# A change to a kernel

A Trainium2 kernel in raw Bass. Each change is traced through the code before it is run; then its result is given, and at the end why.

## The inputs

From the reference program:

~~~python
D_MODEL = 1024
BATCH = 1
SEQ = 512
DEPTH = 2
GRID_W = 64
CTX_LEN = 256
EXPAND = 2
D_INNER = EXPAND * D_MODEL
HG_HEAD_DIM = 128
HG_HEADS = D_INNER // HG_HEAD_DIM
HG_STREAMS = 5
FT_GROUPS = 8
FT_GROUP_DIM = D_INNER // FT_GROUPS
CHUNK = 64
N_MIXERS = 2
N_HGRN = (DEPTH + 1) // 2
N_FOURIER = DEPTH // 2
EPS = 1e-6
DEPTH_2 = 1
N_META = 16
D_RNN = 1024
N_RNN_HEADS = 4
RNN_HEAD_DIM = D_RNN // N_RNN_HEADS
RNN_CONV_WIDTH = 4
RG_LRU_C = 8.0
D_CONV = 1024
CONV_WIDTH = 31
D_FF = 2816
FFN_RESIDUAL_WEIGHT = 0.5
IN_SIZES = (D_RNN, D_RNN, D_CONV, D_CONV, D_MODEL, D_MODEL)
IN_TOTAL = sum(IN_SIZES)
IN_SPLITS = tuple(int(v) for v in np.cumsum(IN_SIZES)[:-1])
_drawn_inputs = setup_inputs
def setup_inputs(seed=0):
    out = dict(first_inputs(seed))
    for name, value in second_inputs(seed + 1).items():
        if name != "x":
            out[name + "_2"] = value
    return out
def setup_inputs(seed=0):
    import zlib
    import numpy as np
    out = dict(_drawn_inputs(seed))
    spreads = {}
    factors = {'ctx': 7.924,
     'c_ctx': 8.0,
     'ada_b': 4.779,
     'norm_g': 3.14,
     'hg_lb_logits': 6.511,
     'hg_norm_g': 4.358,
     'ffn1_norm_2': 6.461,
     'mix_norm_2': 6.388,
     'b_in_2': 9.824,
     'rnn_conv_b_2': 12.127,
     'rg_b_a_2': 61.123,
     'rg_b_x_2': 49.451,
     'conv_dw_b_2': 64.0,
     'conv_ln_g_2': 61.368,
     'conv_ln_b_2': 200.0,
     'conv_b_proj_2': 200.0,
     'ffn2_norm_2': 21.987,
     'final_norm_2': 21.067}
    for name, (base, spread) in spreads.items():
        noise = np.random.default_rng([zlib.crc32(name.encode()), seed]).standard_normal(out[name].shape)
        drawn = base * np.exp(spread * noise) if base else spread * noise
        out[name] = __import__('jax').numpy.asarray(drawn.astype(out[name].dtype))
    for name, factor in factors.items():
        out[name] = (out[name] * factor).astype(out[name].dtype)
    return out
~~~

## The kernel

This version passes the check below. Parts that the changes do not touch are left out, as marked.

~~~python
from contextlib import ExitStack
import numpy as np
import concourse.bass as bass
from concourse import mybir
F32 = mybir.dt.float32
F32R = mybir.dt.float32r
I32 = mybir.dt.int32
ALU = mybir.AluOpType
ACT = mybir.ActivationFunctionType
ds = bass.ds
P = 128
D = 1024
KD = D // P
# ... lines 14 to 22 left out
META = 16
TM = META + T
# ... lines 25 to 33 left out
BLK = KD * P
BF = 258
_sizes = [("c", 2 * KD), ("ada_b0", 16), ("gate_b", 16), ("ada_b1", 16), ("norm_g0", KD), ("norm_g1", KD),
          ("lb", 2 * 2 * HEADS), ("hg_g", 1), ("final_g", KD), ("ffn1_g", KD), ("mix_g", KD),
          ("b_in", 48), ("rw", RW * KD), ("rb", KD), ("b_a", KD), ("b_x", KD), ("lam", KD),
          ("dw", DW * KD), ("dwb", KD), ("ln_g", KD), ("ln_b", KD), ("cpb", KD), ("ffn2_g", KD),
          ("out_g", KD)]
VEC = {}
_at = 0
for _n, _s in _sizes:
# ... lines 44 to 50 stand in the diff
class Own:
    def __init__(self, eng, sem):
        self.eng, self.sem, self.base, self.i, self.per, self.n = eng, sem, 0, 0, 0, 0
    def mark(self, instruction):
        instruction.then_inc(self.sem, 1)
        self.n += 1
    def wait(self, lag=0):
        self.eng.wait_ge(self.sem, self.i * self.per + self.base + self.n - lag)
    def link(self, instruction):
        self.mark(instruction)
        self.wait()
# ... lines 62 to 71 left out
    def take(self, name, shape, dt=F32):
        size = int(np.prod(shape[1:])) * 4
        tensor = self.nc.alloc_sbuf_tensor_at(name, shape, dt, offset=self.at)
        self.at += (size + 31) // 32 * 32
        return tensor
# ... lines 77 to 80 left out
def program(nc, wts, ada_in, gate_in, x_in, ctx_in, meta_in, vec_in, mask_in, ident_in, dft_in, chan_in, out):
    nblocks = wts.shape[0]
    with ExitStack() as top:
# ... lines 84 to 86 left out
        w_raw = g.take("w_raw", [P, 2, BLK])
        w_hi = g.take("w_hi", [P, 2, BLK], F32R)
        w_lo = g.take("w_lo", [P, 2, BLK], F32R)
        vec = g.take("vec", [P, NVEC])
        ones_d = g.take("ones_d", [P, P])
        ones_h = g.take("ones_h", [P, P])
        ident = g.take("ident", [P, P])
        eps = g.take("eps", [P, 1])
        zero = g.take("zero", [P, 1])
        tiny = g.take("tiny", [P, 1])
        unused = g.take("unused", [P, 1])
        ada0 = g.take("ada0", [P, 16, 2])
        ada1 = g.take("ada1", [P, 16, 2])
# ... lines 100 to 107 stand in the diff
        x0 = r.take("x0", [P, KD, T])
        xc = r.take("xc", [P, KD, TC])
        st_sum, st_sq = r.take("st_sum", [P, 2, T]), r.take("st_sq", [P, T])
        st_tmp, st_tmpc = r.take("st_tmp", [P, 2, T]), r.take("st_tmpc", [P, 3, TC])
        r_tail = r.over()
        r = g.over()
        y_hi = r.take("y_hi", [P, HEADS, T], F32R)
        y_lo = r.take("y_lo", [P, HEADS, T], F32R)
        h = r.over()
        h_hi, h_lo = h.take("h_hi", [P, KD, T], F32R), h.take("h_lo", [P, KD, T], F32R)
# ... lines 118 to 122 left out
        z_st = h.take("z_st", [P, T])
        z_cur = h.take("z_cur", [P, T])
        Q = h.take("Q", [P, 2, T])
        K = h.take("K", [P, 2, TA])
        ksum = h.take("ksum", [P, T])
        f_tree = h.take("f_tree", [P, 2, TA])
        V = h.take("V", [P, AT, P])
        KT = h.take("KT", [P, 4, P])
        ST = h.take("ST", [P, TT, P])
        states = h.take("states", [P, 5, 2, P])
# ... lines 133 to 138 stand in the diff
        x1 = f.take("x1", [P, KD, T])
        n1 = {k: f.take(f"n1_{k}", [P, 2 if k == "tmp" else 1, T]) for k in ("sum", "sq", "tmp")}
        g_hi, g_lo = f.take("g_hi", [P, KD, T], F32R), f.take("g_lo", [P, KD, T], F32R)
        F_hi = f.take("F_hi", [P, TT, T], F32R)
        F_lo = f.take("F_lo", [P, TT, T], F32R)
        C_hi = f.take("C_hi", [P, 2, 2, 2, P], F32R)
        C_lo = f.take("C_lo", [P, 2, 2, 2, P], F32R)
        raw = f.over()
        F_raw, C_raw = raw.take("F_raw", [P, TT, T]), raw.take("C_raw", [P, 2, 2, 2, P])
        u_st, zf_st = f.take("u_st", [P, 2, T]), f.take("zf_st", [P, 2, T])
# ... lines 149 to 178 left out
        ps = top.enter_context(nc.psum_tensor("ps", [P, 8, T], F32))
        w_loaded = [sem(f"w_loaded{s}") for s in range(2)]
        hi_ready = [sem(f"hi_ready{s}") for s in range(2)]
        lo_ready = [sem(f"lo_ready{s}") for s in range(2)]
        w_used = [sem(f"w_used{s}") for s in range(2)]
# ... lines 184 to 192 left out
        gate_loaded, gate_used = sem("gate_loaded"), sem("gate_used")
        consts_set = sem("consts_set")
        small = {e: sem(f"small_{e}") for e in ("act", "dve")}
        own_s = {e: sem(f"own_{e}") for e in ("act", "dve")}
        ada_done, ada_copied = sem("ada_done"), sem("ada_copied")
        acc_free = sem("acc_free")
# ... lines 199 to 204 left out
        def residual_sems(tag):
            return {k: sem(f"{tag}_{k}") for k in ("res", "sq", "add")}
        def norm_sems(tag):
            return {k: sem(f"{tag}_{k}") for k in ("sum", "mean", "root", "tmp", "hi", "lo")}
# ... lines 209 to 215 left out
        for f_ in ("f1", "f2"):
            sems = {k: sem(f"{f_}_{k}") for k in ("gate", "up", "hi", "lo")}
            ffn |= {f"{f_}{c}": (sems, n_ * 8) for n_, c in enumerate("abc")}
# ... lines 219 to 225 left out
        def col(name, j, n=1):
            return vec[:, ds(VEC[name] + j, n)]
        def row(t, j):
            return t[:, j] if isinstance(j, int) else t[:, ds(j, 1)].rearrange("p a n -> p (a n)")
        def rate(j):
            return rgc[:, 6:8].rearrange("p a k -> p (a k)")[:, ds(j, 1)]
        class Stream:
# ... lines 233 to 239 left out
            def slot(self, k):
                return k % 2, self.i * (self.per // 2) + (self.base // 2 + k // 2)
            def wait_done(self, eng, k):
                s, use = self.slot(k)
                eng.wait_ge(w_used[s], use + 2)
        block = top.enter_context(nc.Block())
        @block.sync
        def _(sp):
            sp.dma_start(vec[:], vec_in).then_inc(vec_in_s, 16)
            sp.dma_start(x0[:], x_in).then_inc(x_in_s, 16)
            for n, (dst, a, b_) in enumerate(ADA_LOADS):
                sp.dma_start(dst, ada_in[a:b_].rearrange("b p n -> p b n")).then_inc(ada_loaded[n], 16)
            with sp.Fori(0, nblocks // 2) as i:
                for s in range(2):
                    sp.wait_ge(lo_ready[s], i + 1)
                    sp.dma_start(w_raw[:, s], wts[ds(i * 2 + s, 1)].rearrange("a p n -> p (a n)")
                                 ).then_inc(w_loaded[s], 16)
        @block.gpsimd
        def _(pool):
# ... lines 259 to 261 left out
            with pool.Fori(0, HEADS) as i:
                pool.wait_ge(gate_used, i + 1)
                pool.dma_start(gate_raw[:], gate_in[ds(i, 1)].rearrange("a p n -> p (a n)")
                               ).then_inc(gate_loaded, 16)
            pool.wait_ge(w_used[1], 3 * HEADS + 1)
# ... lines 267 to 276 left out
        def _(pe):
# ... lines 278 to 283 left out
            def three(outs, whi, wlo, xhi, xlo, start, stop):
                for n, (w, x) in enumerate(((whi, xhi), (whi, xlo), (wlo, xhi))):
# ... lines 286 to 289 left out
            def take(k):
                s, use = st.slot(k)
                pe.wait_ge(lo_ready[s], use + 2)
                return s
            def tiles(s, outs, xs, ks, start, stop, first=0):
                for n, k in enumerate(ks):
                    c = slice((first + n) * P, (first + n + 1) * P)
                    last = three(outs, w_hi[:, s, c], w_lo[:, s, c], *xs(k),
                                 start=start and n == 0, stop=stop and n == len(ks) - 1)
                return last
            def whole(hi, lo, a=0, b=T):
                return lambda k: ([hi[:, k, a:b]], [lo[:, k, a:b]])
# ... lines 302 to 306 left out
            def mean(N, n, src):
                pe.wait_ge(N["sum"], 1)
                if n == TM:
                    for q in range(2):
                        last = nc.tensor.matmul(ps[:, 6 + q, 0:HALF], ones_d[:], src[:, q * HALF:(q + 1) * HALF],
                                                start=True, stop=True)
                else:
                    last = nc.tensor.matmul(ps[:, 6, 0:n], ones_d[:], src[:, 0:n], start=True, stop=True)
                last.then_inc(N["mean"], 1)
            def tile_cols(t):
                return slice(t * P, (t + 1) * P)
# ... lines 318 to 324 stand in the diff
                pe.wait_ge(ada_loaded[n], 16)
                for k in range(KD):
                    last = nc.tensor.matmul(ps[0:2, n], csil[:, k], raw_[:, :, k * P:(k + 1) * P],
                                            start=k == 0, stop=k == KD - 1)
                last.then_inc(ada_part, 1)
            pe.wait_ge(ident_in_s, 16)
            pe.wait_ge(ada_copied, 1)
            for m_ in range(16):
                last = nc.tensor.transpose(ps[:, 7, 2 * m_:2 * m_ + 2], ada_row[:, m_ // 4, tile_cols(m_ % 4)],
                                           ident[0:2, 0:2])
# ... lines 335 to 346 left out
            def pe_head(i, j):
                def free(k):
                    pe.wait_ge(acc_free, i * 6 + (k + 1))
                def begin_output(k, part):
                    xs = whole(y_hi, y_lo)
                    if part == "a":
                        s = take(k)
                        pe.wait_ge(acc_free, HEADS * 6 + 2)
                        tiles(s, [ps[:, k]], xs, range(4), True, False)
                    elif part == "b":
                        tiles(k % 2, [ps[:, k]], xs, range(4, 8), False, False, 4).then_inc(w_used[k % 2], 1)
                def project(k, part):
# ... lines 359 to 363 left out
                    if part == "a":
                        s = take(k)
                        free(k)
                        xs = whole(h_hi, h_lo)
                        tiles(s, [ps[:, a]], as_cut(N0, xs) if j is None and k == 0 else xs, range(4), True, False)
                    elif part == "b":
                        xs = whole(h_hi, h_lo)
                        last = tiles(k % 2, [ps[:, a]], as_cut(N0, xs) if j is None and k == 0 else xs,
                                     range(4, 8), False, True, 4)
                        if k in (0, 4):
                            last.then_inc(w_used[k % 2], 1)
                    elif part == "c":
                        xs = whole(hc_hi, hc_lo, 0, TC)
                        tiles(k % 2, [ps[:, c, 0:TC]], as_cut(N0C, xs) if j is None and k == 1 else xs,
                              range(8), True, True
# ... lines 379 to 392 stand in the diff
                    pe.wait_ge(act_scan, (j + 1) * ACT_SCAN + n)
                def turn_v(ts):
                    if j is None:
                        return
                    if len(ts) == TT:
                        pe.wait_ge(acc_free, j * 6 + 6)
                    else:
                        act(1)
                    for n, t in enumerate(ts):
                        last = nc.tensor.transpose(ps[:, 6, tile(n)], v_st[:, tile(t)], ident[:])
# ... lines 403 to 427 left out
                def turn_k(g_):
# ... lines 429 to 432 left out
                    for x, (n, d) in enumerate(steps(g_)):
                        last = nc.tensor.transpose(ps[:, 6, tile(x)], K[:, d, tile(ORDER[d][n])], ident[:])
                    last.then_inc(pe_scan, 1)
                def outer(g_):
# ... lines 437 to 440 left out
                    for x, (n, d) in enumerate(steps(g_)):
# ... lines 442 to 454 left out
                def norm():
# ... lines 456 to 458 left out
                    nc.tensor.matmul(ps[:, 5], ones_h[:], osq[:], start=True, stop=True).then_inc(pe_scan, 1)
# ... lines 460 to 475 left out
            def residual(R, trips, nb, xs, n, nk=KD, done=0):
                with pe.Fori(0, trips) as i:
                    st.enter(i, 2 * nb)
                    for a in range(2):
                        o = bank2(2 * a) if n == TM else [ps[:, 2 * a]]
                        for q in range(nb):
# ... lines 482 to 484 left out
                            tiles(s, o, xs, range(q * KD, q * KD + nk), q == 0, q == nb - 1
                                  ).then_inc(w_used[s], 1)
                st.leave(trips)
            st.enter(0, EARLY)
            for k in range(EARLY):
                s = take(k)
                tiles(s, [ps[:, k]], as_cut({"lo": y_cut}, whole(y_hi, y_lo)), range(8, 16), False, True
                      ).then_inc(w_used[s], 1)
            st.leave(1)
            residual(RC, (KD - EARLY) // 2, 2, whole(y_hi, y_lo), T, done=EARLY)
            mean(N1, T, n1["sum"][:, 0])
            def pe_group(i, j):
                def project(k):
# ... lines 498 to 501 left out
                    xs = whole(g_hi, g_lo)
                    tiles(s, [ps[:, k % 2]], as_cut(N1, xs) if j is None and k == 0 else xs, range(8), True, True
                          ).then_inc(w_used[s], 1)
# ... lines 505 to 544 left out
            residual(RF, KD // 2, 2, whole(y_hi, y_lo), T)
# ... lines 546 to 552 left out
            def feed_forward(tags, N, last_tag, n):
                inner = halved(n_hi, n_lo) if n == TM else whole(n_hi, n_lo, META, TM)
                xs = as_cut(N, inner)
                hs = halved(hid_hi, hid_lo) if n == TM else whole(hid_hi, hid_lo, META, TM)
                for tag, count in zip(tags, FF_GROUPS):
                    S, before = ffn[tag]
                    with pe.Fori(0, count) as i:
                        st.enter(i, 2)
                        for k, reader in ((0, "gate"), (1, "up")):
# ... lines 562 to 566 left out
                            tiles(s, o, xs if k == 0 else inner, range(KD), True, True).then_inc(w_used[s], 1)
# ... lines 568 to 575 left out
            with pe.Fori(0, KD // 2) as i:
                st.enter(i, 14)
                for k in range(14):
                    s = take(k)
                    if k in WIDE:
                        p_ = WIDE.index(k)
                        pe.wait_ge(mx_acc, i * 14 + 3 + (WIDE[p_ - 2] if p_ > 1 else WIDE[p_ - 2] - 14))
                        xs = halved(n_hi, n_lo) if k < 6 else whole(n_hi, n_lo, META, TM)
                        o = bank2(2 * (p_ % 2)) if k < 6 else [ps[:, 2 * (p_ % 2)]]
                        tiles(s, o, xs if k else as_cut(NMIX, xs), range(KD), True, True).then_inc(w_used[s], 1)
                        continue
# ... lines 587 to 590 left out
                    for m_ in range(2):
                        last = tiles(s, bank2(4 + 2 * m_), halved(xr_hi, xr_lo), range(2), True, True, 2 * m_)
                    last.then_inc(w_used[s], 1)
# ... lines 594 to 596 left out
            residual(YA, 2, 1, whole(a_hi, a_lo), T)
# ... lines 598 to 602 left out
            residual(YA, 1, 1, whole(a_hi, a_lo), T, done=4)
# ... lines 604 to 607 left out
            residual(YA, 1, 1, whole(a_hi, a_lo), T, done=6)
            residual(YA, KD // 2, 1, as_cut({"lo": ln_lo}, whole(n_hi, n_lo)), T, done=8)
            pe.wait_ge(YA["res"], 2 * KD + 2)
            residual(RM, KD // 2, 1, as_cut({"lo": mg_lo_s}, whole(mg_hi, mg_lo)), T)
# ... lines 612 to 616 left out
        def _(act):
# ... lines 618 to 625 left out
            def cut(k):
                s, use = st.slot(k)
                act.wait_ge(w_loaded[s], use * 16 + 16)
                act.wait_ge(w_used[s], use + 1)
                run(w_hi[:, s], w_raw[:, s], ACT.Copy).then_inc(hi_ready[s], 1)
            def after(k):
                st.wait_done(act, k)
                cut(k + 2)
            def fetch_root():
                run(unused[:], eps[:], ACT.Sqrt)
            def root(N, acc, rt_):
                act.wait_ge(N["mean"], 1)
                run(rt_, acc, ACT.Sqrt, bias=eps[:]).then_inc(N["root"], 1)
            def norm_hi(N, hi, tmp, shift):
                for k in range(KD):
                    act.wait_ge(N["tmp"], k + 1)
                    run(hi(k), tmp(k), ACT.Identity, bias=shift(k)).then_inc(N["hi"], 1)
            def squares(R, src, sq):
                for k in range(KD):
                    if k:
                        act.wait_ge(R["add"], k)
                    run(sq, src(k), ACT.Square).then_inc(R["sq"], 1)
            def square_one(R, m_, src, sq, credit):
                act.wait_ge(R["res"], m_ + (1 + credit))
                act.wait_ge(R["add"], m_ + 2)
                run(sq, src, ACT.Square).then_inc(R["sq"], 1)
            for sem_ in (acc_free, ft_acc, mx_acc):
                act.sem_inc(sem_, 2)
            act.sem_inc(act_scan, ACT_SCAN)
            for tag in ("f1a", "f2a"):
                act.sem_inc(ffn[tag][0]["gate"], 1)
# ... lines 657 to 664 stand in the diff
            run(rgc[:, 1], rgc[:, 0], ACT.Exp, scale=-1.0).then_inc(small["act"], 1)
            act.wait_ge(x_in_s, 16)
            squares(R0, lambda k: x0[:, k], st_sq[:])
            act.wait_ge(xc_in_s, 16)
            act.wait_ge(R0["add"], KD)
            squares(R0C, lambda k: xc[:, k], st_sq[:, 0:TC])
            act.wait_ge(R0C["add"], KD)
            root(N0, ps[:, 6], st_sq[:])
            cut(0)
            cut(1)
            norm_hi(N0, lambda k: h_hi[:, k], lambda k: st_tmp[:, k % 2], lambda k: ada0[:, k, 0:1])
            root(N0C, ps[:, 6, 0:TC], st_tmpc[:, 2])
            norm_hi(N0C, lambda k: hc_hi[:, k], lambda k: st_tmpc[:, k % 2], lambda k: ada0[:, k, 1:2])
            def act_head(i, j, f):
                def pe(n):
                    act.wait_ge(pe_scan, j * PE_SCAN + n)
                def dve(n):
                    act.wait_ge(dve_scan, j * DVE_SCAN + n)
                def stage(k):
                    if i is None:
# ... lines 685 to 691 stand in the diff
                            pe(2)
                        run(q_st[:], a, ACT.Silu).then_inc(acc_free, 1)
                    elif k < 3:
                        if j is not None:
                            dve(1)
                        run(f_st[:, k - 1, TC:TA], a, ACT.Sigmoid)
                        run(f_st[:, k - 1, 0:TC], c[:, 0:TC], ACT.Sigmoid).then_inc(acc_free, 1)
                    elif k == 3:
                        if j is not None:
                            pe(5)
                        run(v_st[:, TC:TA], a, ACT.Copy)
                        run(v_st[:, 0:TC], c[:, 0:TC], ACT.Copy).then_inc(acc_free, 1)
                    elif k == 4:
                        if j is not None:
# ... lines 706 to 713 stand in the diff
                        run(dst, src, ACT.Copy).then_inc(act_scan, 1)
                def squares_of_output():
                    if j is not None:
                        pe(17)
                        run(osq[:], ps[:, 7], ACT.Square).then_inc(act_scan, 1)
                def root_of_output():
                    if j is not None:
                        pe(18)
                        run(rt[:], ps[:, 5], ACT.Sqrt, bias=eps[:]).then_inc(act_scan, 1)
                def cut_output():
                    if f is not None:
                        act.wait_ge(y_ready, f + 1)
                        run(row(y_hi, f), ytmp[:], ACT.Copy).then_inc(y_hi_ready, 1)
# ... lines 727 to 755 left out
            def residual(R, trips, nb, src, sq, sums, ahead=True, done=0):
                def one(i):
                    for a in range(2):
# ... lines 759 to 761 left out
                        if sums:
                            square_one(R, i * 2 + (a + done), src(i * 2 + (a + done)), sq, 2)
# ... lines 764 to 768 left out
                else:
# ... lines 770 to 774 left out
                    for a in range(2):
                        if sums:
                            square_one(R, one_last * 2 + a, src(one_last * 2 + a), sq, 2)
# ... lines 778 to 782 left out
            residual(RC, (KD - EARLY) // 2, 2, lambda m_: row(x1, m_), n1["sq"][:, 0], True, done=EARLY)
# ... lines 784 to 786 left out
            norm_hi(N1, lambda k: g_hi[:, k], lambda k: n1["tmp"][:, k % 2], lambda k: ada1[:, k, 0:1])
            act.wait_ge(dft_in_s, 16)
            run(F_hi[:], F_raw[:], ACT.Copy).then_inc(dft_split["act"], 1)
            act.wait_ge(chan_in_s, 16)
            run(C_hi[:], C_raw[:], ACT.Copy).then_inc(dft_split["act"], 1)
            act.wait_ge(dft_split["dve"], 2)
            def act_group(i, j):
# ... lines 794 to 797 left out
                def stage(k):
# ... lines 799 to 805 left out
                    if k < 2:
                        run(u_st[:, k], ps[:, k % 2], ACT.Copy).then_inc(ft_acc, 1)
                    else:
                        run(zf_st[:, k - 2], ps[:, k % 2], ACT.Silu).then_inc(ft_acc, 1)
                def hi(n, dst, src):
                    if j is not None:
                        pe(n)
                        run(dst, src, ACT.Copy).then_inc(act_ft, 1)
                def tail(m_):
# ... lines 815 to 817 left out
                    run(o_sb[:], ps[:, 5 + 2 * m_, 0:256], ACT.Copy).then_inc(act_ft, 1)
                    dve(5 + 2 * m_)
                    run(row(y_hi, j * 2 + m_), yg[:], ACT.Copy).then_inc(act_ft, 1)
# ... lines 821 to 846 left out
            residual(RF, KD // 2, 2, lambda m_: row(x1, m_), n1["sq"][:, 0], True)
# ... lines 848 to 864 left out
            def feed_forward(tags, last_R, n, last):
                c0 = TM - n
                for tag, count in zip(tags, FF_GROUPS):
                    S, before = ffn[tag]
                    with act.Fori(0, count) as i:
# ... lines 870 to 877 left out
                        run(row(hid_hi, i)[:, c0:TM], hid[:, 0:n], ACT.Copy).then_inc(S["hi"], 1)
                    st.leave(count)
                    final = tag == tags[-1]
                    residual(last_R if final else RP[tag], KD // 2, 1,
                             lambda m_: row(hb, m_)[:, c0:TM], n2["sq"][:, 0, 0:n], final,
# ... lines 883 to 886 left out
            with act.Fori(0, KD // 2) as i:
                st.enter(i, 14)
                own.enter(i, 4)
                def out_of(k, dst, func, bias):
# ... lines 891 to 893 left out
                    run(halves(dst) if n == TM else dst, acc, func, bias=bias).then_inc(mx_acc, 1)
                def heads_out(dst, bias):
                    for a in range(2):
                        last = run(halves(dst[:, a]), ps[:, 4 + 2 * a:6 + 2 * a, 0:HALF], ACT.Sigmoid,
                                   bias=col(bias, i * 2 + a))
                    last.then_inc(mx_acc, 1)
                def b_in(kind, a):
                    return col("b_in", i * 2 + (kind * KD + a))
# ... lines 902 to 904 left out
                out_of(0, gvs[:], ACT.Identity, b_in(2, 0))
                after(1)
                out_of(1, ggs[:], ACT.Sigmoid, b_in(3, 0))
                for a in range(2):
                    after(2 + a)
                    out_of(2 + a, xpad[:, a, RW - 1:RW - 1 + TM], ACT.Identity, b_in(0, a))
                after(4)
                dve(1)
                out_of(4, gvs[:], ACT.Identity, b_in(2, 1))
                for a in range(2):
                    dve(2 + a)
                    run(xr_hi[:, a], xr[:, a], ACT.Copy).then_inc(mx_act, 1)
# ... lines 917 to 926 left out
                out_of(10, row(gate[:, 0], i * 2), ACT.Sigmoid, b_in(4, 0))
                act.wait_ge(mx_acc, i * 14 + (RG_X + 3))
                dve(6)
                for a in range(2):
                    own.link(run(pp[:, a], rr[:, a], ACT.Tanh, scale=rate(i * 2 + (KD + a))))
                    own.link(run(rr[:, a], rr[:, a], ACT.Exp, scale=rate(i * 2 + a)))
                    run((gvs, ggs)[a][:], rr[:, a], ACT.Square).then_inc(mx_act, 1)
                after(11)
                out_of(11, row(gate[:, 1], i * 2), ACT.Sigmoid, b_in(5, 0))
                for a in range(2):
                    dve(7 + a)
                    run(pp[:, a], pp[:, a], ACT.Sqrt, bias=tiny[:]).then_inc(mx_act, 1)
                after(12)
                out_of(12, row(gate[:, 0], i * 2 + 1), ACT.Sigmoid, b_in(4, 1))
                for a in range(2):
                    dve(9 + a)
                    run(row(a_hi, i * 2 + a), yst[:, a], ACT.Copy).then_inc(mx_act, 1)
                after(13)
                out_of(13, row(gate[:, 1], i * 2 + 1), ACT.Sigmoid, b_in(5, 1))
# ... lines 946 to 961 left out
            run(n2["sq"][:, 0, 0:T], ps[:, 7], ACT.Sqrt, bias=eps[:]).then_inc(ln_act, 1)
            st.enter(0, 2)
            for a in range(2):
                after(a)
                for k in range(4 * a, 4 * a + 4):
                    act.wait_ge(ln_norm, k + 1)
                    run(cv[:, k], cv[:, k], ACT.Silu, bias=col("ln_b", k)).then_inc(ln_silu, 1)
                    act.wait_ge(ln_silu, k + 1)
                    run(n_hi[:, k, 0:T], cv[:, k], ACT.Copy).then_inc(ln_hi, 1)
            st.leave(1)
            with act.Fori(0, KD // 2) as i:
                st.enter(i, 2)
                for a in range(2):
                    after(a)
                    act.wait_ge(mg_sum, i * 2 + (a + 1))
                    run(row(mg_hi, i * 2 + a), mt[:, a], ACT.Copy).then_inc(mg_hi_s, 1)
            st.leave(KD // 2)
            residual(RM, KD // 2, 1, lambda m_: row(hb, m_)[:, META:TM], n2["sq"][:, 0, 0:T], True)
# ... lines 980 to 987 left out
        def _(dve):
# ... lines 989 to 992 left out
            tt, ts, stt = v.tensor_tensor, v.tensor_scalar, v.scalar_tensor_tensor
# ... lines 994 to 997 left out
            def cut(k):
                s, use = st.slot(k)
                dve.wait_ge(hi_ready[s], use + 1)
                tt(w_lo[:, s], w_raw[:, s], w_hi[:, s].bitcast(F32), ALU.subtract).then_inc(lo_ready[s], 1)
            def after(k):
                cut(k + 2)
# ... lines 1004 to 1010 left out
                        v.tensor_copy(acc, sq).then_inc(R["add"], 1)
            def norm_apply(N, src, gain, shift, tmp, rt_, hi, lo, inverted=False):
# ... lines 1013 to 1015 left out
                for k in range(KD + 1):
                    if k < KD:
                        if k > 1:
                            dve.wait_ge(N["lo"], k - 1)
                        stt(tmp(k), src(k), gain(k), rt_, ALU.mult, ALU.mult).then_inc(N["tmp"], 1)
                    if k:
                        dve.wait_ge(N["hi"], k)
                        stt(lo(k - 1), tmp(k - 1), shift(k - 1), hi(k - 1).bitcast(F32), ALU.add, ALU.subtract
# ... lines 1024 to 1035 left out
            for s in range(2):
                dve.sem_inc(lo_ready[s], 1)
            for R in (RC, RF, RM, RD1, RD2, *RP.values()):
                dve.sem_inc(R["res"], 2)
            dve.sem_inc(dve_ft, 1)
            dve.sem_inc(YA["res"], 2)
            for tag in ("f1a", "f2a"):
                dve.sem_inc(ffn[tag][0]["up"], 1)
                dve.sem_inc(ffn[tag][0]["lo"], 1)
            v.memset(ones_d[:], 1.0 / D)
            v.memset(ones_h[:], 1.0 / P)
            v.memset(eps[:], EPS)
            v.memset(tiny[:], 2.0 ** -100)
            v.memset(zero[:], 0.0).then_inc(consts_set, 1)
            dve.wait_ge(vec_in_s, 16)
            lb = vec[:, VEC["lb"]:VEC["lb"] + 4 * HEADS].rearrange("p (n c) -> p n c", n=2)
            own.link(tt(lbt[:, 0], lb[:, 0], lb[:, 1], ALU.max))
            tt(lbt[:, 1:3], lb, lbt[:, 0:1].broadcast_to([P, 2, 2 * HEADS]), ALU.subtract).then_inc(consts_set, 1)
            lam = vec[:, VEC["lam"]:VEC["lam"] + KD]
# ... lines 1055 to 1067 stand in the diff
            own.link(tt(w, w, z, ALU.mult))
            own.link(tt(w2, w, w, ALU.mult))
            own.link(ts(p_, w2, 1.0 / 19, None, ALU.mult))
            for n in range(17, 1, -2):
                own.link(stt(p_, p_, 1.0 / n, w2, ALU.add, ALU.mult))
            own.link(stt(p_, p_, 1.0, w, ALU.add, ALU.mult))
            own.link(ts(rgc[:, 5], lam, -1.0, 0.0, ALU.mult, ALU.max))
            own.link(stt(p_, p_, 2.0, rgc[:, 5], ALU.mult, ALU.add))
            ts(rgc[:, 6], p_, -8.0, None, ALU.mult)
            own.mark(ts(rgc[:, 7], p_, 8.0, None, ALU.mult))
            sum_squares(R0, KD, st_sum[:, 0], st_sq[:])
            dve.wait_ge(R0["add"], KD)
            dve.sem_inc(N0["sum"], 1)
            sum_squares(R0C, KD, st_sum[:, 1, 0:TC], st_sq[:, 0:TC])
            dve.wait_ge(R0C["add"], KD)
            dve.sem_inc(N0C["sum"], 1)
# ... lines 1084 to 1087 left out
            own.mark(v.reciprocal(st_sq[:], st_sq[:]))
# ... lines 1089 to 1096 left out
            for n in range(2):
                own.mark(stt(scale[:, n], ada0[:, 8:16, n:n + 1].rearrange("p k n -> p (k n)"), 1.0, g0,
                             ALU.add, ALU.mult))
            own.wait()
            norm_apply(N0, lambda k: x0[:, k], lambda k: scale[:, 0, k:k + 1], lambda k: ada0[:, k, 0:1],
                       lambda k: st_tmp[:, k % 2], st_sq[:], lambda k: h_hi[:, k], lambda k: h_lo[:, k], inverted=True)
            norm_apply(N0C, lambda k: xc[:, k], lambda k: scale[:, 1, k:k + 1], lambda k: ada0[:, k, 1:2],
                       lambda k: st_tmpc[:, k % 2], st_tmpc[:, 2], lambda k: hc_hi[:, k], lambda k: hc_lo[:, k])
            dve.wait_ge(const_in_s, 16)
            def tree(l):
                if l == 0:
                    return f_st[:]
                at = TA - (TA >> (l - 1))
                return f_tree[:, :, at:at + (TA >> l)]
            def dve_head(i, j, f):
                def pe(n):
                    dve.wait_ge(pe_scan, j * PE_SCAN + n)
                def mine(n):
                    dve.wait_ge(dve_scan, j * DVE_SCAN + n)
# ... lines 1116 to 1121 stand in the diff
                    dve.wait_ge(acc_free, i * 6 + 7)
                    if j is not None:
                        mine(11)
                        pe(17)
                    for d in range(2):
                        own.mark(ts(f_st[:, d], f_st[:, d], lbt[:, 5, ds(i + d * HEADS, 1)],
                                    lbt[:, 4, ds(i + d * HEADS, 1)], ALU.mult, ALU.add))
                    own.wait()
                    own.mark(ts(K[:], f_st[:], -1.0, 1.0, ALU.mult, ALU.add))
                    tt(Q[:], q_st[:].unsqueeze(1).broadcast_to([P, 2, T]), f_st[:, :, TC:TA], ALU.mult)
                    own.wait()
                    tt(ksum[:], K[:, 0, TC:TA], K[:, 1, TC:TA], ALU.add).then_inc(gates_ready, 1)
                def place(l, bank, signal=False):
# ... lines 1135 to 1138 left out
                    else:
                        own.mark(last)
                def merge(l):
# ... lines 1142 to 1146 left out
                    own.mark(tt(tree(l + 1), prev[:, :, :, 0], prev[:, :, :, 1], ALU.mult))
                    if l == 0:
                        place(LEVELS, 4)
                    own.wait()
# ... lines 1151 to 1162 left out
                def passed(g_):
# ... lines 1164 to 1166 left out
                    for x, n in enumerate(range(2 * g_, min(2 * g_ + 2, 5))):
                        if n == 0:
                            own.mark(v.tensor_copy(states[:, 0], acc[:, 0:2]))
                        else:
                            if x or g_ == 0:
                                own.wait()
                            for d in range(2):
                                tile_ = ORDER[d][n]
                                last = stt(states[:, n, d], states[:, n - 1, d], whole_tile[:, d, tile_:tile_ + 1],
# ... lines 1176 to 1178 left out
                                else:
                                    own.mark(last)
# ... lines 1181 to 1184 left out
                def gate_output():
                    if f is not None:
                        own.link(stt(ytmp[:], ps[:, 7], col("hg_g", 0), rt[:], ALU.mult, ALU.mult))
                        tt(ytmp[:], ytmp[:], z_cur[:], ALU.mult).then_inc(y_ready, 1)
                def cut_output():
                    if f is not None:
                        dve.wait_ge(y_hi_ready, f + 1)
                        tt(row(y_lo, f), ytmp[:], row(y_hi, f).bitcast(F32), ALU.subtract).then_inc(y_cut, 1)
                def take_z():
                    if j is not None:
# ... lines 1195 to 1202 stand in the diff
                    cut_output()
                    return
                next_block(0)
                merge(0)
                merge(1)
                merge(2)
                next_block(1)
                merge(3)
                merge(4)
                merge(5)
                next_block(2)
                merge(6)
# ... lines 1215 to 1227 stand in the diff
            st.enter(0, 6)
            dve_head(0, None, None)
            st.leave(1)
            st.enter(0, 6)
            dve_head(1, 0, None)
            st.leave(1)
            with dve.Fori(0, HEADS - 2) as f:
                st.enter(f, 6)
                own.enter(f, PER["head"])
# ... lines 1237 to 1243 left out
            def residual(R, trips, nb, out_row, factor, n, sums, N=None, ahead=True, done=0):
                if sums and not done:
                    open_sums(R, *sums)
                def one(i, cuts):
                    for a in range(2):
# ... lines 1249 to 1256 left out
                        stt(r_, acc, factor(m_), r_, ALU.mult, ALU.add).then_inc(R["res"], 1)
# ... lines 1258 to 1274 left out
            for k in range(EARLY):
                after(k)
                st.wait_done(dve, k)
                stt(x1[:, k], ps[:, k], gates[:, k, 0:1], x1[:, k], ALU.mult, ALU.add).then_inc(RC["res"], 1)
                add_square(RC, k, *sums)
            st.leave(1)
            residual(RC, (KD - EARLY) // 2, 2, lambda m_: row(x1, m_), lambda m_: row(gates, m_)[:, 0:1], T,
                     sums, N1, done=EARLY)
            own.link(stt(scale[:, 2], ada1[:, 8:16, 0:1].rearrange("p k n -> p (k n)"), 1.0,
                         vec[:, VEC["norm_g1"]:VEC["norm_g1"] + KD], ALU.add, ALU.mult))
            norm_apply(N1, lambda k: x1[:, k], lambda k: scale[:, 2, k:k + 1], lambda k: ada1[:, k, 0:1],
                       lambda k: n1["tmp"][:, k % 2], n1["sq"][:, 0], lambda k: g_hi[:, k], lambda k: g_lo[:, k])
            dve.wait_ge(dft_split["act"], 1)
            tt(F_lo[:], F_raw[:], F_hi[:].bitcast(F32), ALU.subtract).then_inc(dft_split["dve"], 1)
            dve.wait_ge(dft_split["act"], 2)
            flat = "p a b c d -> p (a b c d)"
            tt(C_lo[:].rearrange(flat), C_raw[:].rearrange(flat), C_hi[:].rearrange(flat).bitcast(F32),
               ALU.subtract).then_inc(dft_split["dve"], 1)
            dve.wait_ge(dft_split["dve"], 2)
            def dve_group(i, j):
                def lo(n, dst, src, hi):
                    if j is not None:
                        dve.wait_ge(act_ft, j * 8 + n)
                        tt(dst, src, hi.bitcast(F32), ALU.subtract).then_inc(dve_ft, 1)
                def next_block(k):
                    if i is not None:
                        after(k)
                def mirror(m_):
# ... lines 1303 to 1307 left out
                    tt(yf[:, 1:256], e[:, 1:256], o_sb[:, 1:256], ALU.subtract)
# ... lines 1309 to 1313 left out
                    tt(row(y_lo, j * 2 + m_), yg[:], row(y_hi, j * 2 + m_).bitcast(F32), ALU.subtract
                       ).then_inc(dve_ft, 1)
                next_block(0)
                lo(1, u_lo[:, 0], ps[:, 4], u_hi[:, 0])
                lo(2, u_lo[:, 1], ps[:, 5], u_hi[:, 1])
                next_block(1)
                lo(3, p_lo[:, 0], ps[:, 6], p_hi[:, 0])
                lo(4, p_lo[:, 1], ps[:, 7], p_hi[:, 1])
                next_block(2)
                mirror(0)
                next_block(3)
# ... lines 1325 to 1335 left out
            residual(RF, KD // 2, 2, lambda m_: row(x1, m_), lambda m_: row(gates, m_ + KD)[:, 0:1], T,
# ... lines 1337 to 1339 left out
            for k in range(KD):
                stt(hb[:, k, META:TM], x1[:, k], col("final_g", k), n1["sq"][:, 0], ALU.mult, ALU.mult
                    ).then_inc(RA["res"], 1)
            dve.wait_ge(RA["res"], KD)
            dve.sem_inc(NF1["sum"], 1)
            def block_norm(N, name, n):
                c0 = TM - n
                norm_apply(N, lambda k: hb[:, k, c0:TM], lambda k: col(name, k), lambda k: zero[:],
                           lambda k: n2["tmp"][:, k % 2, 0:n], n2["sq"][:, 0, 0:n],
                           lambda k: n_hi[:, k, c0:TM], lambda k: n_lo[:, k, c0:TM])
            def feed_forward(tags, last_R, N, n, last):
                c0 = TM - n
                for tag, count in zip(tags, FF_GROUPS):
                    S, before = ffn[tag]
                    with dve.Fori(0, count) as i:
# ... lines 1355 to 1364 left out
                        tt(row(hid_lo, i)[:, c0:TM], hid[:, 0:n], row(hid_hi, i)[:, c0:TM].bitcast(F32),
                           ALU.subtract).then_inc(S["lo"], 1)
# ... lines 1367 to 1369 left out
                    residual(last_R if final else RP[tag], KD // 2, 1, lambda m_: row(hb, m_)[:, c0:TM],
# ... lines 1371 to 1374 left out
            own.mark(v.memset(vpad[:, 0:DW - 1], 0.0))
# ... lines 1376 to 1378 left out
            with dve.Fori(0, KD // 2) as i:
                st.enter(i, 14)
                own.enter(i, PER["mix"])
# ... lines 1382 to 1387 left out
                def tap(a, t):
                    dst = (row(cv, i * 2 + a), odd_taps)[t % 2]
                    src = vpad[:, META + t:META + t + T]
                    w_ = col("dw", i * 2 + (t * KD + a))
                    if t > 1:
                        own.wait(1)
                    if t == 0:
                        own.mark(ts(dst, src, w_, col("dwb", i * 2 + a), ALU.mult, ALU.add))
                    elif t == 1:
                        own.mark(ts(dst, src, w_, None, ALU.mult))
                    else:
                        own.mark(stt(dst, src, w_, dst, ALU.mult, ALU.add))
                    if t == DW - 1:
                        own.wait()
                        dst = row(cv, i * 2 + a)
                        own.link(tt(dst, dst, odd_taps, ALU.add))
                taps = [(a, t) for a in range(2) for t in range(DW)]
                def some_taps(count):
                    for _ in range(count):
# ... lines 1407 to 1419 left out
                for t in range(RW):
                    for a in range(2):
                        src = xpad[:, a, t:t + TM]
                        w_ = col("rw", i * 2 + (t * KD + a))
                        if t:
                            own.wait(1)
                        if t == 0:
                            own.mark(ts(xr[:, a], src, w_, col("rb", i * 2 + a), ALU.mult, ALU.add))
                        elif t < RW - 1:
                            own.mark(stt(xr[:, a], src, w_, xr[:, a], ALU.mult, ALU.add))
                        elif a == 0:
                            stt(xr[:, a], src, w_, xr[:, a], ALU.mult, ALU.add).then_inc(mx_dve, 1)
                        else:
                            own.wait()
                            stt(xr[:, a], src, w_, xr[:, a], ALU.mult, ALU.add).then_inc(mx_dve, 1)
                after(4)
                for a in range(2):
                    actv(1 + a)
                    tt(xr_lo[:, a], xr[:, a], xr_hi[:, a].bitcast(F32), ALU.subtract).then_inc(mx_dve, 1)
# ... lines 1439 to 1452 left out
                for a in range(2):
                    actv(3 + a)
                    tt(ii[:, a], ii[:, a], xr[:, a], ALU.mult)
                    stt(pp[:, a], (gvs, ggs)[a][:], 1.0, pp[:, a], ALU.add, ALU.mult).then_inc(mx_dve, 1)
# ... lines 1457 to 1467 left out
                for a in range(2):
                    actv(7 + a)
                    tt(row(a_lo, i * 2 + a), yst[:, a], row(a_hi, i * 2 + a).bitcast(F32), ALU.subtract
# ... lines 1471 to 1477 left out
            dve.sem_inc(conv_done, 1)
            lroot = n2["sq"][:, 0, 0:T]
            def gated(i, a, done):
# ... lines 1481 to 1484 left out
                tt(row(gate[:, 0], m_), ps[:, 2 * (a % 2)], row(gate[:, 0], m_), ALU.mult).then_inc(YA["res"], 1)
# ... lines 1486 to 1491 left out
            for k in range(KD):
                tt(cv[:, k], cv[:, k], ps[:, 6], ALU.subtract).then_inc(ln_dve, 1)
# ... lines 1494 to 1500 left out
            for a in range(2):
                gated(0, a, 6)
                for k in range(4 * a, 4 * a + 5):
                    if k < 4 * a + 4:
                        stt(cv[:, k], cv[:, k], col("ln_g", k), lroot, ALU.mult, ALU.mult).then_inc(ln_norm, 1)
                    if k > 4 * a:
                        dve.wait_ge(ln_hi, k)
                        tt(n_lo[:, k - 1, 0:T], cv[:, k - 1], n_hi[:, k - 1, 0:T].bitcast(F32), ALU.subtract
                           ).then_inc(ln_lo, 1)
            st.leave(1)
            with dve.Fori(0, KD // 2) as i:
                st.enter(i, 2)
                for a in range(2):
# ... lines 1514 to 1516 left out
                    stt(mt[:, a], ps[:, 2 * a], col("cpb", m_), row(gate[:, 1], m_), ALU.add, ALU.mult
                        ).then_inc(YA["res"], 1)
                    dve.wait_ge(YA["res"], i * 2 + (a + KD + 3))
                    tt(mt[:, a], mt[:, a], row(gate[:, 0], m_), ALU.add).then_inc(mg_sum, 1)
                    dve.wait_ge(mg_hi_s, m_ + 1)
                    tt(row(mg_lo, m_), mt[:, a], row(mg_hi, m_).bitcast(F32), ALU.subtract).then_inc(mg_lo_s, 1)
            st.leave(KD // 2)
            residual(RM, KD // 2, 1, lambda m_: row(hb, m_)[:, META:TM], lambda m_: 1.0, T,
# ... lines 1525 to 1530 left out
            for k in range(KD):
                stt(fin[:, k], hb[:, k, META:TM], col("out_g", k), n2["sq"][:, 0, 0:T], ALU.mult, ALU.mult
# ... lines 1533 to 1535 left out
def _blocks(w, ks=None):
    w = np.asarray(w)
    k, m = w.shape[0] // P, w.shape[1] // P
    tiles = w.reshape(k, P, m, P).transpose(2, 1, 0, 3)
    groups, at = [], 0
    for n in ks or (KD,) * (k // KD):
        part = tiles[:, :, at:at + n]
# ... lines 1543 to 1617 left out
    return masks, np.eye(P, dtype=np.float32), np.ascontiguousarray(seq), np.ascontiguousarray(chan)
# ... lines 1619 to 1635 left out
~~~

## The check

Each version is built for the chip and then run in the instruction-level simulator with its race detector on. The run must end, and the outputs must be finite and agree with the reference within bounds. A version can fail by a data race, a semaphore race, a deadlock, NaN or inf, wrong values, a read of memory that it has not written, or a refusal by the build. The simulator fills memory that was never written with NaN and refuses most reads of bytes that still belong to an earlier tile.

## Change 1, to the kernel above

~~~diff
--- before.py
+++ after.py
@@ -44,7 +44,7 @@
     VEC[_n] = _at
     _at += _s
 NVEC = _at
-PER = {"head": 25, "mix": 74}
+PER = {"head": 25 + 2 * (KD - 1), "mix": 74}
 WIDE = (0, 1, 2, 3, 4, 5, 7, 8, 10, 11, 12, 13)
 RG_A, RG_X = 6, 9
 ORDER = ((0, 1, 2, 3, 4), (1, 0, 5, 4, 3))
@@ -100,8 +100,6 @@
         gates = g.take("gates", [P, 16, 2])
         scale = g.take("scale", [P, 3, KD])
         csil = g.take("csil", [P, KD, 2])
-        c_hi = g.take("c_hi", [P, KD, 2], F32R)
-        c_lo = g.take("c_lo", [P, KD, 2], F32R)
         lbt = g.take("lbt", [P, 6, 2 * HEADS])
         rgc = g.take("rgc", [P, 8, KD])
         r = g.over()
@@ -133,6 +131,7 @@
         osq, rt, ytmp = h.take("osq", [P, T]), h.take("rt", [P, T]), h.take("ytmp", [P, T])
         masks = h.take("masks", [P, LEVELS + 1, P], I32)
         gate_raw = h.take("gate_raw", [P, BLK])
+        modulated = h.take("modulated", [P, 2, P])
         ada_raw = (r_tail.take("ada_raw0", [P, 4, BLK]), h_tail.take("ada_raw1", [P, 12, BLK]))
         ada_row = r_tail.take("ada_row", [2, 4, T])
         f = r.over()
@@ -318,7 +317,8 @@
             pe.sem_inc(w_used[0], 1)
             pe.sem_inc(w_used[1], 1)
             pe.sem_inc(gate_used, 1)
-            pe.wait_ge(consts_set, 4)
+            pe.wait_ge(consts_set, 1)
+            pe.wait_ge(small["act"], 1)
             for n, (raw_, a, b_) in enumerate(ADA_LOADS):
                 if n == 3:
                     mean(N0, T, st_sum[:, 0])
@@ -379,14 +379,11 @@
                               ).then_inc(w_used[k % 2], 1)
                     else:
                         free(k)
-                        pe.wait_ge(gate_loaded, i * 16 + 16)
-                        for n in range(KD):
-                            last = nc.tensor.matmul(ps[:, c, 2:4], gate_raw[:, n * P:(n + 1) * P], csil[:, n],
-                                                    start=n == 0, stop=n == KD - 1)
-                        last.then_inc(gate_used, 1)
+                        pe.wait_ge(gate_used, i + 2)
+                        nc.tensor.matmul(ps[:, c, 2:4], modulated[:, 0], ones_h[:, 0:2], start=True, stop=True)
                         s = take(k)
-                        tiles(s, [ps[:, c, 0:2]], whole(c_hi, c_lo, 0, 2), range(8), True, True
-                              ).then_inc(w_used[s], 1)
+                        nc.tensor.matmul(ps[:, c, 0:2], modulated[:, 1], ones_h[:, 0:2], start=True, stop=True
+                                         ).then_inc(w_used[s], 1)
                 def dve(n):
                     pe.wait_ge(dve_scan, j * DVE_SCAN + n)
                 def act(n):
@@ -657,8 +654,6 @@
             act.wait_ge(vec_in_s, 16)
             run(csil[:], vec[:, VEC["c"]:VEC["c"] + 2 * KD].rearrange("p (k n) -> p k n", n=2), ACT.Silu
                 ).then_inc(small["act"], 1)
-            act.wait_ge(small["act"], 1)
-            run(c_hi[:], csil[:], ACT.Copy).then_inc(small["act"], 1)
             act.wait_ge(consts_set, 2)
             run(lbt[:, 1:3], lbt[:, 1:3], ACT.Exp).then_inc(small["act"], 1)
             act.wait_ge(consts_set, 3)
@@ -685,7 +680,12 @@
                         if j is not None and k < EARLY:
                             after(k)
                         return
-                    after(k)
+                    if k == 3:
+                        s, _ = st.slot(5)
+                        st.wait_done(act, k)
+                        act.sem_inc(hi_ready[s], 1)
+                    else:
+                        after(k)
                     a, c = ps[:, k % 2], ps[:, 2 + k % 2]
                     if k == 0:
                         if j is not None:
@@ -706,8 +706,9 @@
                             act.wait_ge(z_taken, j + 1)
                         run(z_st[:], a, ACT.Silu).then_inc(acc_free, 1)
                     else:
-                        run(row(ada1, i), c[:, 0:2], ACT.Identity, bias=col("ada_b1", i))
-                        run(row(gates, i), c[:, 2:4], ACT.Identity, bias=col("gate_b", i)).then_inc(acc_free, 1)
+                        run(row(ada1, i), c[:, 0:2], ACT.Identity, bias=col("ada_b1", i), scale=float(P))
+                        run(row(gates, i), c[:, 2:4], ACT.Identity, bias=col("gate_b", i), scale=float(P)
+                            ).then_inc(acc_free, 1)
                 def copy(n, dst, src):
                     if j is not None:
                         pe(n)
@@ -1055,13 +1056,11 @@
             own.link(ts(rgc[:, 0], lam, -1.0, None, ALU.mult))
             tt(rgc[:, 0], rgc[:, 0], lam, ALU.max).then_inc(consts_set, 1)
             dve.wait_ge(small["act"], 2)
-            tt(c_lo[:], csil[:], c_hi[:].bitcast(F32), ALU.subtract).then_inc(consts_set, 1)
-            dve.wait_ge(small["act"], 3)
             own.link(tt(lbt[:, 3], lbt[:, 1], lbt[:, 2], ALU.add))
             own.link(v.reciprocal(lbt[:, 3], lbt[:, 3]))
             own.link(tt(lbt[:, 4], lbt[:, 1], lbt[:, 3], ALU.mult))
             own.mark(ts(lbt[:, 5], lbt[:, 4], -1.0, 1.0, ALU.mult, ALU.add))
-            dve.wait_ge(small["act"], 4)
+            dve.wait_ge(small["act"], 3)
             z, w, w2, p_ = rgc[:, 1], rgc[:, 2], rgc[:, 3], rgc[:, 4]
             own.link(ts(w, z, 2.0, None, ALU.add))
             own.link(v.reciprocal(w, w))
@@ -1116,6 +1115,25 @@
                 def next_block(k):
                     if i is not None or k < EARLY:
                         after(k)
+                def modulation():
+                    if i is None:
+                        return
+                    s, use = st.slot(5)
+                    dve.wait_ge(gate_loaded, i * 16 + 16)
+                    dve.wait_ge(w_loaded[s], use * 16 + 16)
+                    dve.wait_ge(w_used[s], use - 1)
+                    for n in range(KD):
+                        for a, raw in enumerate((gate_raw[:], w_raw[:, s])):
+                            src = raw[:, n * P:(n + 1) * P]
+                            if n == 0:
+                                own.mark(ts(modulated[:, a], src, csil[:, n, 0:1], None, ALU.mult))
+                                continue
+                            own.wait(0 if n == KD - 1 and a else 1)
+                            last = stt(modulated[:, a], src, csil[:, n, 0:1], modulated[:, a], ALU.mult, ALU.add)
+                            if n < KD - 1:
+                                own.mark(last)
+                            else:
+                                last.then_inc((gate_used, lo_ready[s])[a], 1)
                 def prepare():
                     if i is None:
                         return
@@ -1195,8 +1213,11 @@
                         v.tensor_copy(z_cur[:], z_st[:]).then_inc(z_taken, 1)
                 if j is None:
                     if i is not None:
-                        for k in range(6):
+                        for k in range(3):
                             after(k)
+                        modulation()
+                        after(4)
+                        after(5)
                         prepare()
                     invert_root()
                     gate_output()
@@ -1215,13 +1236,15 @@
                 invert_root()
                 passed(0)
                 gate_output()
-                next_block(3)
+                if i is None:
+                    next_block(3)
                 mine(9)
                 passed(1)
                 cut_output()
                 take_z()
                 mine(10)
                 passed(2)
+                modulation()
                 next_block(4)
                 prepare()
                 next_block(5)
~~~

### Trace

1. The hunks in order.
 - `PER["head"]` goes from 25 to `25 + 2 * (KD - 1)` = 39.
 - `c_hi` and `c_lo` leave the global area; `modulated` [P, 2, P], 1024 bytes, joins `h` after `gate_raw`.
 - PE start: `consts_set` 4 becomes 1, plus `small["act"]` 1.
 - PE block 5: two one-shot matmuls from `modulated` into bank 3, columns 2:4 and 0:2, gated by `gate_used` and `lo_ready[1]`.
 - ACT: the `c_hi` copy goes; stage 3 does `sem_inc(hi_ready[1])` in place of `cut(5)`; stage 5 gains `scale=float(P)`.
 - DVE setup: the `c_lo` subtract goes and the last wait drops from 4 to 3.
 - DVE heads: new `modulation()`, in place of `after(3)`.

2. Setup counts. ACT now marks `small["act"]` for `csil` (1), lbt Exp (2) and rgc Exp (3). DVE waits 2 before adding lbt rows, so the Exp has landed, and waits 3 before using `rgc[:, 1]`. On `consts_set`, DVE gives zero memset 1, lbt subtract 2 and max 3; ACT waits for 2 and 3. PE needs `ones_d`, written before the marked memset on the same in-order engine, and `csil`, covered by `small["act"]` 1. No printed wait still asks for 4.

3. Arithmetic. Formerly out[m] = sum over n and p of W[p, n*128+m] * c[p, n]. Now `modulated[p, m]` sums over n on DVE, and the matmul against `ones_h[:, 0:2]` (1/128) sums over p and divides by 128. The Trainium skill (ScalarE: Activation LUTs) gives func(scale * in + bias), so scale 128 restores the sum and leaves the bias alone. Is column 1 lost? Only `csil[:, n, 0:1]` is used, so both output columns hold the x-conditioned value. Printed readers of `ada1` and `gates` take `0:1` only, so column 1 has no visible consumer.

4. Own counts. For n = 0 both operations are marked; for n = 1..6 both are; n = 7 marks neither. That is 14 = 2*(8-1), matching 25 + 14 = 39. At (1,0) marks are (0,0),(0,1); lag 1 leaves (0,0) complete, which is the operand. At (1,1) the marks include (1,0), and lag 1 guarantees (0,1). At (7,0) lag 1 guarantees (6,0). At (7,1) lag 0 guarantees (6,1). The accumulator is therefore never read before it lands, as the VectorE page's same-engine warning requires.

5. `gate_used`. PE gives 1 at the start. Pool load 0 waits 1; DVE waits `gate_loaded` 16, and (7,0) raises `gate_used` to 2. PE waits i + 2 = 2, and pool load 1 waits 2. At i = 15 PE waits 17, which DVE's sixteenth increment gives. Could DVE satisfy pool's first wait instead of PE? Its first increment follows load 0, which follows that wait; ordered. All earlier reads of `gate_raw` are complete or precede (7,0) in order.

6. Slot 1, head 0: blocks 1, 3, 5 are uses 0, 1, 2. Loading use 2 needs `lo_ready[1]` >= 3: the initial 1, block 1's cut and block 3's cut. DVE waits `w_loaded[1]` >= 48. The last stt brings `lo_ready[1]` to 4, which is `take(5)`'s use + 2, and also the loader's threshold for use 3. Only DVE reads that block now, so `w_raw` is free at that moment. Block 7 (use 3) on ACT waits `w_used[1]` >= 4, met after PE's block 5.

7. `hi_ready[1]`. Can the sequencer's `sem_inc` overtake block 3's marked activation? Stage 3 first runs `st.wait_done(act, k)`: `w_used[1]` >= use + 2, which needs PE's block 3, hence `lo_ready`, hence DVE's wait on `hi_ready`. The activation has finished and its waiter has passed. The next DVE wait is use 3 + 1 = 4: cuts 1 and 3, the `sem_inc`, and block 7's cut. No subset meets it.

8. Reuse of `modulated`. Head i+1 first writes after `w_used[1]` >= use - 1. With use = 5 that is 4, the value after PE's use 2, the previous block 5. PE's gate matmul precedes that one, and the TensorE page says matmuls complete in program order. For head 0 the threshold is 1, the initial increment, and nothing has been read. A middle head, i = 7, has use 23 and threshold 22 = use 20 + 2. After head 15, pool waits `w_used[1]` >= 49 = use 47 + 2, so loads into the overlaid area follow the last read.

9. Overlay and space. `ada_raw1` is 48 KiB. `modulated` sits past the whole run of head buffers and `gate_raw`. Even if it overlapped, DVE reaches it only after `norm_apply`, which needs `ada0` and so the consumed ada blocks. Growth is 1024 bytes less 128 bytes; the full total needs left-out lines.

10. PSUM. The two groups share bank 3 in sequence. The second start clears bits, not the data in columns 2:4. `free(k)` still stands before both, and stage 5 waits for the second through `w_used`. Both matmuls are fp32 with [128,128] and [128,2] operands, which is legal.

11. Does delaying block 5's readiness close a cycle? In a steady head, `lo_ready` for block 5 used to come before `passed(1)`; now it follows `passed(2)`. DVE's `passed(2)` needs PE's `outer(2)`. If PE issued `project(5)` ahead of `outer(2)`, both would hang. PE's issue order is in lines 460 to 475, left out, so it is not decided here. The next DVE steps, `next_block(4)`, `prepare` and `next_block(5)`, depend on stage 4 and on block 5 being used, the latter after `modulation()`. ACT's stage 4 already waits `z_taken` from `take_z`, which is before `modulation()`, so nothing there loops back.

12. Prologue and epilogue. With j None, DVE cuts 2, 3, 4, modulates, then cuts 6 and 7; ACT's stages match. With i None, `modulation()` returns and `next_block(3)` is kept for the early blocks, matching ACT's branch. Each raw block gets exactly one `lo_ready` increment.

13. Weighing. No printed line gives a race, a bad count or a wrong value. The riskiest new access is the rewrite of single-buffered `modulated`, closed by `dve.wait_ge(w_used[s], use - 1)`. The remaining doubt is the unseen PE order against the later `modulation()`, a possible deadlock. The forecast is a pass.

Verdict before the run: it passes the check (chance of passing: 76 in 100).

### Result

The version passed the check. It also gave the right result on a Trainium2 chip.

## Why change 1 passed

A near version failed with a data race:

~~~text
RaceCondition: Single-core race (core 0)
READ(modulated_97) without proper synchronization with prior op WRITE(modulated_97) which is DVE instruction #107, but this READ is only synchronized with DVE instructions through #106.
[cut]
~~~

From that version to this one:

~~~diff
--- before.py
+++ after.py
@@ -1129,5 +1129,5 @@
                                 own.mark(ts(modulated[:, a], src, csil[:, n, 0:1], None, ALU.mult))
                                 continue
-                            own.wait(1)
+                            own.wait(0 if n == KD - 1 and a else 1)
                             last = stt(modulated[:, a], src, csil[:, n, 0:1], modulated[:, a], ALU.mult, ALU.add)
                             if n < KD - 1:
~~~

`modulation()` sums two accumulators alternately, each `stt` reading what the previous one for the same `a` wrote. With every step marked, `own.wait(1)` suffices: only the other accumulator's latest write may be pending. The last trip breaks that pattern. For `n` 0 to 6 there are 14 marks, but at `n == KD - 1` the `a` = 0 `stt` increments `gate_used` and adds no own mark. The newest mark before the final `stt` is therefore still that of (6, 1), the very write it reads. `own.wait(0 if n == KD - 1 and a else 1)` asks for all 14.

The near version's `own.wait(1)` asks for 13 there, which reaches (6, 0) only. Its message fits: `modulated` is read while synchronized through DVE #106, and the unsynchronized write is #107. Those are likely (6, 0) and (6, 1); the message names neither the reading line nor the trip.

The rule comes from the code's mark count and from the Trainium skill (VectorE: DVE Perf Modes), which says the DRAIN does not make a same-engine read-after-write safe and a semaphore does. The skill also lets one intervening DVE op remove the hazard, as (7, 0) would, while the message still demands the semaphore. The near version on a chip was not run.

The trace in hindsight. The forecast was right. Step 4 decided it: 14 marks, lag 1 at (7, 0) reaching (6, 0), lag 0 at (7, 1) reaching (6, 1). Step 8 closed reuse: `use` = 5 gives threshold 4, and `use` = 23 gives 22, both the value after the previous block 5. Steps 6 and 7 closed the slot 1 counts, 4 on `lo_ready` and 4 on `hi_ready`. Step 11 left PE's order of `project(5)` against `outer(2)` open, since those lines are left out; the completed run shows no deadlock. Step 9 left the space total open; the successful build settles it.

To carry over. When interleaved accumulator chains wait with a lag on a shared count, recount the last trip if its operations signal other semaphores: an unmarked neighbour makes the old lag too large by one.
